# A change to a kernel

A Trainium2 kernel in Tile. Each change is traced through the code before it is run; then its result is given, and at the end why.

## The reference

~~~python
import jax, jax.numpy as jnp
from jax import lax
import numpy as np
D_MODEL = 2048
BATCH = 1
SEQ = 512
DEPTH = 1
HEAD_DIM = 128
N_HEADS_A = D_MODEL // 256
N_KV_A = max(1, N_HEADS_A // 4)
N_HEADS_B = D_MODEL // 256
GRID_W = 64
NA_ROWS = 8
NA_COLS = 16
Q_BLOCK = 128
ROPE_THETA = 10000.0
ROPE_AXIS_DIM = HEAD_DIM // 2
D_FF = -(-(8 * D_MODEL) // (3 * 256)) * 256
NORM_EPS = 1e-6
IN_SPLITS = (
    N_HEADS_A * HEAD_DIM,
    N_KV_A * HEAD_DIM,
    N_KV_A * HEAD_DIM,
    N_HEADS_B * HEAD_DIM,
    N_HEADS_B * HEAD_DIM,
    N_HEADS_B * HEAD_DIM,
    D_MODEL,
    D_MODEL,
)
D_IN = sum(IN_SPLITS)
kernel_name = "hybrid_gqa_natten_gated_encoder_block"
def rms_norm(x, w):
    xf = x.astype(jnp.float32)
    y = xf * lax.rsqrt(jnp.mean(xf * xf, axis=-1, keepdims=True) + NORM_EPS)
    return (y * w.astype(jnp.float32)).astype(x.dtype)
def axial_rope_tables(S):
    t = jnp.arange(S, dtype=jnp.int32)
    row = (t // GRID_W).astype(jnp.float32)
    col = (t % GRID_W).astype(jnp.float32)
    inv = ROPE_THETA ** (-jnp.arange(0, ROPE_AXIS_DIM, 2, dtype=jnp.float32) / ROPE_AXIS_DIM)
    ang = jnp.concatenate([row[:, None] * inv[None], col[:, None] * inv[None]], axis=-1)
    return jnp.cos(ang), jnp.sin(ang)
def apply_rope(x, cos, sin):
    xf = x.astype(jnp.float32).reshape(*x.shape[:-1], HEAD_DIM // 2, 2)
    x0, x1 = xf[..., 0], xf[..., 1]
    c = cos[None, :, None, :]
    s = sin[None, :, None, :]
    out = jnp.stack([x0 * c - x1 * s, x0 * s + x1 * c], axis=-1)
    return out.reshape(x.shape).astype(x.dtype)
def global_gqa(q, k, v):
    B, S, HQ, hd = q.shape
    KVH = k.shape[2]
    G = HQ // KVH
    nb = S // Q_BLOCK
    scale = hd ** -0.5
    qb = q.reshape(B, nb, Q_BLOCK, KVH, G, hd).transpose(1, 0, 2, 3, 4, 5)
    def one_block(qblk):
        s = jnp.einsum('bqkgd,bskd->bkgqs', qblk, k).astype(jnp.float32) * scale
        p = jax.nn.softmax(s, axis=-1).astype(v.dtype)
        return jnp.einsum('bkgqs,bskd->bqkgd', p, v)
    o = lax.map(one_block, qb)
    return o.transpose(1, 0, 2, 3, 4, 5).reshape(B, S, HQ * hd)
def neighbourhood_attention(q, k, v, rpb):
    B, S, H, hd = q.shape
    rows = S // GRID_W
    kr = min(NA_ROWS, rows)
    nk = kr * NA_COLS
    nb = S // Q_BLOCK
    scale = hd ** -0.5
    t = jnp.arange(S, dtype=jnp.int32)
    r = t // GRID_W
    col = t % GRID_W
    rs = jnp.clip(r - kr // 2, 0, rows - kr)
    cs = jnp.clip(col - NA_COLS // 2, 0, GRID_W - NA_COLS)
    key_r = rs[:, None, None] + jnp.arange(kr, dtype=jnp.int32)[None, :, None]
    key_c = cs[:, None, None] + jnp.arange(NA_COLS, dtype=jnp.int32)[None, None, :]
    shape3 = (S, kr, NA_COLS)
    idx = (key_r * GRID_W + key_c).reshape(nb, Q_BLOCK, nk)
    rel_r = jnp.broadcast_to(key_r - r[:, None, None] + (NA_ROWS - 1), shape3).reshape(nb, Q_BLOCK, nk)
    rel_c = jnp.broadcast_to(key_c - col[:, None, None] + (NA_COLS - 1), shape3).reshape(nb, Q_BLOCK, nk)
    qb = q.reshape(B, nb, Q_BLOCK, H, hd).transpose(1, 0, 2, 3, 4)
    def one_block(args):
        qblk, ib, rr, rc = args
        kb = k[:, ib]
        vb = v[:, ib]
        bias = rpb[:, rr, rc].astype(jnp.float32)
        s = jnp.einsum('bqhd,bqnhd->bhqn', qblk, kb).astype(jnp.float32) * scale + bias[None]
        p = jax.nn.softmax(s, axis=-1).astype(v.dtype)
        return jnp.einsum('bhqn,bqnhd->bqhd', p, vb)
    o = lax.map(one_block, (qb, idx, rel_r, rel_c))
    return o.transpose(1, 0, 2, 3, 4).reshape(B, S, H * hd)
def setup_inputs(seed: int = 0) -> dict:
    key = jax.random.key(seed)
    ks = jax.random.split(key, 20)
    f32 = jnp.float32
    D = D_MODEL
    def w(k, shape, fan_in):
        return jax.random.normal(k, shape, f32) * (fan_in ** -0.5)
    def gain(k, shape):
        return 1.0 + 0.05 * jax.random.normal(k, shape, f32)
    return {
        "x": jax.random.normal(ks[0], (BATCH, SEQ, D), f32),
        "c": jax.random.normal(ks[1], (BATCH, D), f32),
        "w_ada": w(ks[2], (DEPTH, D, 6 * D), D) * 0.5,
        "b_ada": 0.02 * jax.random.normal(ks[3], (DEPTH, 6 * D), f32),
        "norm1_w": gain(ks[4], (DEPTH, D)),
        "w_in": w(ks[5], (DEPTH, D, D_IN), D),
        "q_norm_w": gain(ks[6], (DEPTH, HEAD_DIM)),
        "k_norm_w": gain(ks[7], (DEPTH, HEAD_DIM)),
        "nat_rpb": 0.1 * jax.random.normal(ks[8], (DEPTH, N_HEADS_B, 2 * NA_ROWS - 1, 2 * NA_COLS - 1), f32),
        "w_oa": w(ks[9], (DEPTH, N_HEADS_A * HEAD_DIM, D), N_HEADS_A * HEAD_DIM),
        "w_ob": w(ks[10], (DEPTH, N_HEADS_B * HEAD_DIM, D), N_HEADS_B * HEAD_DIM),
        "w_out": w(ks[11], (DEPTH, D, D), D),
        "norm2_w": gain(ks[12], (DEPTH, D)),
        "w_ffn_gate": w(ks[13], (DEPTH, D, D_FF), D),
        "w_ffn_up": w(ks[14], (DEPTH, D, D_FF), D),
        "w_ffn_down": w(ks[15], (DEPTH, D_FF, D), D_FF),
        "final_w": gain(ks[16], (D,)),
    }
def reference(x, c, w_ada, b_ada, norm1_w, w_in, q_norm_w, k_norm_w, nat_rpb,
              w_oa, w_ob, w_out, norm2_w, w_ffn_gate, w_ffn_up, w_ffn_down, final_w):
    B, S, D = x.shape
    cos, sin = axial_rope_tables(S)
    offs = np.cumsum(IN_SPLITS)[:-1].tolist()
    c_act = jax.nn.silu(c)
    for l in range(DEPTH):
        mod = c_act @ w_ada[l] + b_ada[l]
        sh1, sc1, g1, sh2, sc2, g2 = [m[:, None, :] for m in jnp.split(mod, 6, axis=-1)]
        h = rms_norm(x, norm1_w[l]) * (1.0 + sc1) + sh1
        proj = h @ w_in[l]
        qa, ka, va, qb, kb, vb, ga, gb = jnp.split(proj, offs, axis=-1)
        qa = qa.reshape(B, S, N_HEADS_A, HEAD_DIM)
        ka = ka.reshape(B, S, N_KV_A, HEAD_DIM)
        va = va.reshape(B, S, N_KV_A, HEAD_DIM)
        qa = apply_rope(rms_norm(qa, q_norm_w[l]), cos, sin)
        ka = apply_rope(rms_norm(ka, k_norm_w[l]), cos, sin)
        ya = global_gqa(qa, ka, va)
        yb = neighbourhood_attention(
            qb.reshape(B, S, N_HEADS_B, HEAD_DIM),
            kb.reshape(B, S, N_HEADS_B, HEAD_DIM),
            vb.reshape(B, S, N_HEADS_B, HEAD_DIM),
            nat_rpb[l])
        merged = jax.nn.sigmoid(ga) * (ya @ w_oa[l]) + jax.nn.sigmoid(gb) * (yb @ w_ob[l])
        x = x + g1 * (merged @ w_out[l])
        h2 = rms_norm(x, norm2_w[l]) * (1.0 + sc2) + sh2
        ff = (jax.nn.silu(h2 @ w_ffn_gate[l]) * (h2 @ w_ffn_up[l])) @ w_ffn_down[l]
        x = x + g2 * ff
    return rms_norm(x, final_w)
_drawn_inputs = setup_inputs
def setup_inputs(seed=0):
    import zlib
    import numpy as np
    out = dict(_drawn_inputs(seed))
    spreads = {}
    factors = {'b_ada': 3.074,
     'norm1_w': 8.0,
     'q_norm_w': 8.0,
     'k_norm_w': 8.0,
     'nat_rpb': 8.0,
     'norm2_w': 3.782}
    for name, (base, spread) in spreads.items():
        noise = np.random.default_rng([zlib.crc32(name.encode()), seed]).standard_normal(out[name].shape)
        drawn = base * np.exp(spread * noise) if base else spread * noise
        out[name] = __import__('jax').numpy.asarray(drawn.astype(out[name].dtype))
    for name, factor in factors.items():
        out[name] = (out[name] * factor).astype(out[name].dtype)
    return out
~~~

## The kernel

This version passes the check below. Parts that the changes do not touch are left out, as marked.

~~~python
import collections
import functools
import itertools
from contextlib import ExitStack
import numpy as np
import concourse.bass as bass
import concourse.tile as tile
from concourse import mybir
from concourse._compat import with_exitstack
from concourse.masks import make_identity
F32 = mybir.dt.float32
F32R = mybir.dt.float32r
# ... lines 13 to 15 left out
P = 128
D = 2048
T = 512
NT = T // P
KT = D // P
HD = 128
GRID_W = 64
ROWS = T // GRID_W
WIN = 16
HALF = WIN // 2
DFF = 5632
FT = DFF // P
EPS = 1e-6
# ... lines 29 to 38 stand in the diff
def grid_order(a):
    n, d = a.shape
    return np.ascontiguousarray(a.reshape(GRID_W, ROWS, d).transpose(1, 0, 2)).reshape(n, d)
def ada_columns(w):
    both = np.stack([w[:, D:2 * D], w[:, :D]])
    return np.ascontiguousarray(both.reshape(2, D, KT, P).transpose(2, 0, 3, 1)).reshape(2 * D, D)
def rope_tables():
    t = np.arange(T)
    row = (t // GRID_W).astype(np.float32)
    col = (t % GRID_W).astype(np.float32)
    ax = HD // 2
    inv = (np.float32(10000.0) ** (-np.arange(0, ax, 2, dtype=np.float32) / np.float32(ax))).astype(np.float32)
    ang = np.concatenate([row[:, None] * inv[None], col[:, None] * inv[None]], axis=-1).astype(np.float32)
    cos = np.repeat(np.cos(ang).astype(np.float32), 2, axis=1)
    sin = np.repeat(np.sin(ang).astype(np.float32), 2, axis=1)
# ... lines 54 to 74 stand in the diff
    small = ctx.enter_context(tc.tile_pool(name="small", bufs=4))
    ps = ctx.enter_context(tc.tile_pool(name="ps", bufs=1, space=bass.MemoryType.PSUM))
    edge = ctx.enter_context(tc.tile_pool(name="edge", bufs=1, side="right"))
# ... lines 78 to 80 left out
    aside = tc.alloc_tile_pool(name="aside", bufs=2, side="right")
    wbufs = {"raw": 4, "w": 3, "at": 0}
    wq = None
    taken = collections.Counter()
    def buffer(tag, shape, dt, first, name=None):
        more = {"raw": 1, "whl": 2}[tag] if wq else 0
        taken[tag] += 1
        n = taken[tag] % (first + more)
        return (wp if n < first else wq).tile(shape, dt, tag=tag, name=name or tag, bufs=first if n < first else more)
    def restart():
        taken.update({t: -1 - taken[t] for t in ("raw", "whl")})
    def raw_tile(name="raw"):
        return buffer("raw", [P, 1024], F32, wbufs["raw"], name)
# ... lines 94 to 97 left out
    dram = ctx.enter_context(tc.tile_pool(name="dram", bufs=1, space=bass.MemoryType.DRAM))
    def bank(tag):
        return ps.tile([P, 512], F32, tag=tag, name=tag, bufs={"mm": 4, "S": 2, "T": 1, "Y": 1}[tag])
# ... lines 101 to 105 left out
    def split(hi, lo, src, eng=V):
        S.activation(hi, src, AF.Copy)
        eng.tensor_sub(lo, src, hi)
    def pair(pool, tag, width, bufs):
        return (pool.tile([P, width], F32R, tag=tag + "h", name=tag + "h", bufs=bufs),
                pool.tile([P, width], F32R, tag=tag + "l", name=tag + "l", bufs=bufs))
# ... lines 112 to 115 left out
    def unit(w, k0, nk, c0, ncol):
        raw = raw_tile()
        r3 = raw[:, :nk * ncol].rearrange("p (k n) -> p k n", k=nk)
        nc.sync.dma_start(r3, w[k0 * P:(k0 + nk) * P, c0:c0 + ncol].rearrange("(k p) n -> p k n", p=P))
        return raw[:, :nk * ncol], r3
    def wsplit(w, k0, nk, c0, ncol, eng=V):
        raw, _ = unit(w, k0, nk, c0, ncol)
        hi, lo = wtiles()
        split(hi[:, :nk * ncol], lo[:, :nk * ncol], raw, eng)
        v = lambda t: t[:, :nk * ncol].rearrange("p (k n) -> p k n", k=nk)
        return v(hi), v(lo)
    bg = []
    later = []
    soon = []
# ... lines 130 to 144 stand in the diff
        due = [f for n, f in soon if n <= 0]
        soon[:] = [(n - 1, f) for n, f in soon if n > 0]
        for f in due:
            f()
        if later:
# ... lines 150 to 156 stand in the diff
            try:
                next(bg[0])
            except StopIteration:
                bg.pop(0)
                advance()
    def form1(ws, c0, g, xs, banks, evac, eng=V):
        nk = 8 // g
        n = len(xs)
        for k0 in range(0, n, nk):
            m = min(nk, n - k0)
            for w, bs in zip(ws, banks):
                hi, lo = wsplit(w, k0, m, c0, g * P, eng)
                for kk in range(m):
                    xh, xl = xs[k0 + kk]
                    for j in range(g):
                        sl = slice(j * P, (j + 1) * P)
                        mm3(bs[j], hi[:, kk, sl], lo[:, kk, sl], xh, xl, k0 + kk == 0, k0 + kk == n - 1)
# ... lines 174 to 177 left out
    def form2(w, c0, xs, evac, r0=0, eng=V, tiles=range(NT), tags=("mm",) * NT):
        n = len(xs)
        banks = {i: bank(tags[i]) for i in tiles}
        for k0 in range(0, n, 2):
            m = min(2, n - k0)
            hi, lo = wsplit(w, r0 + k0, m, c0, 512, eng)
            for kk in range(m):
                xh, xl = xs[k0 + kk]
                for i in tiles:
                    sl = slice(i * P, (i + 1) * P)
# ... lines 188 to 200 left out
        V.scalar_tensor_tensor(r, t, 1.5, r, op0=ALU.add, op1=ALU.mult)
# ... lines 202 to 204 left out
        S.activation(junk, src, AF.Square, accum_out=acc)
    def row_rstd(acc):
        ssq = small.tile([P, 1], F32, tag="ssq", name="ssq")
        V.reduce_sum(ssq, acc, axis=AX.X)
        return rsqrt_mean(ssq, D, 1)
    p_x = tc.alloc_tile_pool(name="p_x", bufs=1, side="right")
    vrow = io.tile([P, 512], F32, tag="io", name="vrow")[:112, :P]
    row = lambda ap: ap.rearrange("o (k p) -> (o k) p", p=P)
# ... lines 213 to 226 left out
    with tc.high_priority():
        S.activation(cact, vps[:, 0:16], AF.Silu, bias=z)
# ... lines 229 to 237 left out
    accp = aside
    def ada_units(cols, w):
        nj = len(cols)
        nk = 1024 // (nj * w)
        for k0 in range(0, KT, nk):
            raw = raw_tile()
            r4 = raw.rearrange("p (k c n) -> p k c n", k=nk, c=nj)
            for j, col in enumerate(cols):
                src = w_ada[k0 * P:(k0 + nk) * P, col:col + w]
# ... lines 247 to 262 stand in the diff
        V.tensor_add(s[:, sl], y[:, :n], b_s[:, sl])
        V.tensor_add(t[:, sl], y[:, n:2 * n], b_t[:, sl])
        V.scalar_tensor_tensor(s[:, sl], s[:, sl], 1.0, nw[:, sl], op0=ALU.add, op1=ALU.mult)
    def ada_mod(sh, sc, k0, n, to):
        for acc in ada_acc((sc + k0 * P, sh + k0 * P), n * P):
            if acc is None:
                yield
        def total():
            y = bank(mod["bank"])
            for j in range(2 * n):
                nc.tensor.matmul(y[:, j:j + 1], acc[:, j * P:(j + 1) * P], ones[:, 0:1], start=True, stop=True)
            ada_done(y, k0, n, *to)
        soon.append((1, total))
    def ada_gate(col, q, dst):
        for acc in ada_acc((col + q * 512,), 512):
            if acc is None:
                yield
        def total():
            y = bank(mod["bank"])
            nc.tensor.matmul(y, ones, acc[:, :512], start=True, stop=True)
            o = io.tile([P, 512], F32, tag="io", name="ada_o")
            nc.sync.dma_start(o[0:1, :], b_ada[:, col + q * 512:col + (q + 1) * 512])
            V.tensor_add(o[0:1, :], o[0:1, :], y[0:1, :])
            nc.sync.dma_start(dst[q], o[0:1, :])
        soon.append((1, total))
# ... lines 288 to 306 left out
    turn = itertools.cycle("SST")
# ... lines 308 to 334 left out
    sg_b = [dram.tile([P, T], F32, name=f"sgb{j}") for j in range(KT)]
    kv_b = [bank("mm") for _ in range(NT)]
    hT = []
    sn = const.tile([P, KT], F32, name="sn")
    V.scalar_tensor_tensor(sn, b_sc1, 1.0, n1, op0=ALU.add, op1=ALU.mult)
    def ada1_part(k, j, y):
        raw = p_x.tile([P, D], F32, tag="raw", name="raw", bufs=3)
        (nc.sync if 2 * k + j < 3 else nc.gpsimd).dma_start(raw, ada1_w[(2 * k + j) * P:(2 * k + j + 1) * P, :])
        V.scalar_tensor_tensor(raw, raw, 1.0, call, op0=ALU.mult, op1=ALU.mult, accum_out=y)
# ... lines 344 to 352 left out
    def features(k0, k1):
        with tc.high_priority():
            for k in range(k0, k1):
                hf = io.tile([P, T], F32, tag="io", name="hf")
                V.scalar_tensor_tensor(hf, xnT[k], s1[:, k:k + 1], r, op0=ALU.mult, op1=ALU.mult)
                hT.append(pair(p_h, f"h{k}", T, 1))
                hi, lo = hT[k]
                S.activation(hi, hf, AF.Identity, bias=t1[:, k:k + 1])
                V.scalar_tensor_tensor(lo, hf, t1[:, k:k + 1], hi, op0=ALU.add, op1=ALU.subtract)
    A_ENDS, B_ENDS = (0, 1, 2, 4, 8, 12, 16), (0, 2, 6, 10, 14, 16)
    GROUPS = ((QA, q_acc, A_ENDS), (GA, g_acc[:4], A_ENDS), (GA + 512, g_acc[4:8], B_ENDS), (GA + 1024, g_acc[8:], B_ENDS))
    ada1_part(0, 0, p_x.tile([P, 24], F32, tag="first", name="ada_y", bufs=1)[:, 0:1])
    r = token_rstd()
    ada1_part(0, 1, p_x.tile([P, 24], F32, tag="second", name="ada_y", bufs=1)[:, 0:1])
    g1_d, g2_d = ([dram.tile([1, 512], F32, name=f"g{n}d{q}") for q in range(4)] for n in (1, 2))
    mods.extend(ada_mod(3 * D, 4 * D, k, 2, (s2, b_sc2, n2, t2, b_sh2)) for k in range(0, KT, 2))
    mods.extend(ada_gate(2 * D, q, g1_d) for q in range(4))
    mods.extend(ada_gate(5 * D, q, g2_d) for q in range(4))
    for k1 in range(1, KT + 1):
        features(k1 - 1, k1)
        if k1 <= 2 or k1 % 2 == 0:
            a0 = k1 - (1 if k1 <= 2 else 2)
            ks = range(a0, k1)
            hi, lo = wsplit(w_in, a0, len(ks), KA, 512)
            for k in ks:
                for i in range(NT):
                    sl = slice(i * P, (i + 1) * P)
                    nc.tensor.matmul(kv_b[i], hT[k][0][:, sl], hi[:, k - a0], start=k == 0, stop=False)
                    nc.tensor.matmul(kv_b[i], hT[k][0][:, sl], lo[:, k - a0], start=False, stop=False)
                for i in range(NT):
                    sl = slice(i * P, (i + 1) * P)
                    nc.tensor.matmul(kv_b[i], hT[k][1][:, sl], hi[:, k - a0], start=False, stop=k == KT - 1)
# ... lines 385 to 389 left out
        for c0, accs, ends in GROUPS:
# ... lines 391 to 394 left out
            for k in range(a0, k1, 2):
                m = min(2, k1 - k)
                hi, lo = wsplit(w_in, k, m, c0, 512)
                ws.update({k + e: (hi[:, e], lo[:, e]) for e in range(m)})
            for i, acc in enumerate(accs):
                sl = slice(i * P, (i + 1) * P)
                b = bank(next(turn))
                for k in range(a0, k1):
                    (wh, wl), (hh, hl) = ws[k], hT[k]
                    if accs is q_acc:
                        mm3(b, hh[:, sl], hl[:, sl], wh, wl, k == a0, k == k1 - 1)
                    else:
                        mm3(b, wh[:, sl], wl[:, sl], hh, hl, k == a0, k == k1 - 1)
                if a0 == 0:
                    S.activation(acc, b, AF.Copy)
# ... lines 410 to 416 stand in the diff
    for j in range(12):
        nc.sync.dma_start(sg_a[j], g_acc[j])
# ... lines 419 to 425 stand in the diff
    def gates(dst, base, j0, j1, eng=V):
        for j in range(j0, j1, 2):
            form1([w_in], base + j * P, 2, hT, [[bank("mm"), bank("mm")]], keep_gate(dst[j:]), eng)
    p_a = tc.alloc_tile_pool(name="p_a", bufs=1, side="right")
    nc.sync.dma_start(rp, rope.rearrange("p (i s d) -> p i s d", i=NT, s=2))
    nw = {}
    for nm, w in (("q", q_norm_w), ("k", k_norm_w)):
        nw[nm] = small.tile([P, HD], F32, tag=f"nw{nm}", name=f"nw{nm}", bufs=1)
        nc.sync.dma_start(nw[nm], w.partition_broadcast(P).rearrange("p o d -> p (o d)"))
    def head_ssq(src, nh, acc):
        for h in range(nh):
            junk = io.tile([P, 512], F32, tag="io", name="junk")[:, :HD]
            S.activation(junk, src[:, h * HD:(h + 1) * HD], AF.Square, accum_out=acc[:, h:h + 1])
    def norm_rope(src, nh, i, r, w, dst):
        n = nh * HD
        h3 = lambda a: a[:, :n].rearrange("p (h d) -> p h d", h=nh)
        bt = lambda a: a.unsqueeze(1).to_broadcast([P, nh, a.shape[1]])
        a, b, rot = (p_a.tile([P, 512], F32, tag="rt", name="rt", bufs=3) for _ in range(3))
        for h in range(nh):
# ... lines 445 to 458 left out
        for i, src in enumerate(srcs):
# ... lines 460 to 462 left out
    def normed(srcs, nh, w, dst):
        rs = rstds(srcs, nh)
        for i, r in enumerate(rs):
            norm_rope(srcs[i], nh, i, r, w, dst)
            yield
    def values():
        for i in range(NT):
            v = st(F32R)
            vA.append((v[:, :256], v[:, 256:]))
            split(*vA[i], kv[i][:, 256:])
# ... lines 473 to 475 left out
    q = pair(p_a, "q", 4 * T, 1)
    bg.extend([normed(kv, 2, nw["k"], kT), normed(q_acc, 4, nw["q"], q), values()])
    q1 = [st(F32) for _ in range(NT)]
    mod["steps"] = 1
    form2(w_in, QA + 512, hT, lambda i, b: S.activation(q1[i], b, AF.Copy))
    mod["steps"] = 0
    while bg or soon:
# ... lines 483 to 491 stand in the diff
        V.tensor_scalar(mx, mx, -scale, None, op0=ALU.mult)
        e = pool.tile([P, 512], F32, tag="e", name="e", bufs=bufs)[:, :w]
        sm = small.tile([P, 1], F32, tag="sm", name="sm")
        S.activation(e, src, AF.Exp, bias=mx, scale=scale, accum_out=sm)
# ... lines 496 to 502 left out
    def att_a(h, q, j, kv):
        kh, kl = (t[:, kv * T:(kv + 1) * T] for t in kT)
        vs = slice(kv * HD, (kv + 1) * HD)
        pts = []
        for i in range(NT):
            if i % 2 == 0:
                pts.append(pair(p_a, "pt", 2 * T, 3))
            sl = slice(j * T + i * P, j * T + (i + 1) * P)
# ... lines 511 to 517 left out
            split(hi, lo, tp.rearrange("p (k q) -> p k q", k=NT))
        yb = bank("Y")
        for n, pt in enumerate(pts):
            ys = yb[:, n * 256:(n + 1) * 256]
            for k in range(NT):
                ks = slice(k * 256, (k + 1) * 256)
# ... lines 524 to 527 left out
    q = pair(p_a, "q", 4 * T, 1)
    bg.append(normed(q1, 4, nw["q"], q))
    gates(sg_a, GA, 12, 16)
    while bg or soon:
        pump()
    for h in range(4):
# ... lines 534 to 543 stand in the diff
    def half(t, n=2):
        return t.rearrange("p (a q n) -> p a q n", q=2, n=256) if n == 2 else t.rearrange("p (q n) -> p q n", q=2)
    def form_pool(name, side):
        return tc.alloc_tile_pool(name=name, bufs=1, side=side, reuse_waits="tile")
    def split7(parts, tiles, kinds):
        d = {}
        for (src, views), (hi, lo), rs in zip(parts, tiles, kinds):
            split(hi, lo, src)
# ... lines 552 to 554 left out
    def wforms(w, k0, c0, turned=False):
        rt = []
        for a in range(2):
            raw, r3 = unit(w, k0 + 2 * a, 2, c0, 512)
            rt.append((raw, r3[:, :, :256], r3[:, :, 256:]))
        (_, b11, b12), (r1, b21, b22) = rt
        ta = wq.tile([P, 1024], F32, tag="ta", name="ta", bufs=2)
        tb = wq.tile([P, 1024], F32, tag="tb", name="tb", bufs=1)
# ... lines 563 to 569 left out
        col = lambda e: lambda t: t.rearrange("p (q n) -> p q n", q=2)[:, :, e * 256:(e + 1) * 256]
# ... lines 571 to 574 left out
    def group7(wsrc, xs, order, dst, turned=False, after=None):
        bk = {r: bank(BANK[r]) for r in ORDER}
        for n, s in enumerate(order):
            w = wsrc(s)
            for r in ORDER:
                (wh, wl), (xh, xl) = w[r], xs[s][r]
                for q in range(2):
                    for c in range(2):
                        o = bk[r][:, c * 256:(c + 1) * 256]
                        cs = slice(c * P, (c + 1) * P)
# ... lines 585 to 610 left out
    wq = form_pool("wq", "right")
    x_in = [form_pool(f"x{s}", "left") for s in range(KT // 4)]
    c_in = form_pool("cin", "right")
# ... lines 614 to 620 stand in the diff
        sa0, sa1, sb0, sb1 = (half(t)[:, n] for t in (sa, sb) for n in range(2))
        V.tensor_add(sa0, a21, a22)
        V.tensor_sub(sa1, sa0, a11)
        V.tensor_sub(sb1, a12, sa1)
        V.tensor_sub(sb0, a11, a21)
        x56, x3 = pair(x_in[s], "x56", 1024, 1), pair(x_in[s], "x3", 512, 1)
        split(*x56, sa)
        split(*x3, sb[:, 512:])
        for q in range(2):
            split(*(t[:, 256:] for t in hT[4 * s + q]), sb[:, q * 256:(q + 1) * 256])
        plain = lambda j, t: tuple(Blocks([hT[4 * s + 2 * j + q][e][:, t * 256:(t + 1) * 256] for q in range(2)])
                                   for e in range(2))
        d = {1: plain(0, 0), 7: plain(0, 1), 2: plain(1, 0), 4: plain(1, 1), 3: tuple(half(t, 1) for t in x3)}
        d.update({r: tuple(half(t)[:, n] for t in x56) for n, r in enumerate((5, 6))})
        return d
    hx = {s: h_forms(s) for s in range(KT // 4)}
# ... lines 637 to 643 stand in the diff
        c = c_in.tile([P, 2048], F32, tag="c", name="cin", bufs=1)
        if turned:
            v = c.rearrange("p (t c n) -> p t c n", t=2, c=2)
            dst = [[v[:, t, :, f * 256:(f + 1) * 256] for f in range(2)] for t in range(2)]
        else:
            v = quads(c)
            dst = (v[:, 0, 0], v[:, 1, 0]), (v[:, 0, 1], v[:, 1, 1])
# ... lines 651 to 657 stand in the diff
    while soon:
        pump()
    wbufs["at"] = 0
# ... lines 661 to 664 left out
    wq = None
    restart()
    p_h.release()
# ... lines 668 to 695 stand in the diff
        pt = [t.rearrange("p (k q) -> p k q", k=NT) for t in pair(p_b, "pt", NT * T, 1)]
        for i in range(NT):
            sl = slice(i * P, (i + 1) * P)
            k0, k1 = KR[i]
            w = (k1 - k0) * P
            sc = bank("S")
            ks = slice(k0 * P, k1 * P)
            mm3(sc[:, :w], q[0][:, sl], q[1][:, sl], k[0][:, ks], k[1][:, ks], True, True)
            s = p_b.tile([P, 384], F32, tag="sb", name="sb", bufs=2)[:, :w]
            V.scalar_tensor_tensor(s, sc[:, :w], SCALE, bm[:, MS[i]:MS[i] + w], op0=ALU.mult, op1=ALU.add)
            e = softmax(p_b, s, 1.0, w, 3, True)
            tp = bank("T")
            for j in range(k1 - k0):
                nc.tensor.transpose(tp[:, j * P:(j + 1) * P], e[:, j * P:(j + 1) * P], ident)
            split(pt[0][:, k0:k1, sl], pt[1][:, k0:k1, sl], tp[:, :w].rearrange("p (k q) -> p k q", q=P))
        yb = bank("Y")
        qr = {0: (0, 2), 1: (0, 3), 2: (1, 4), 3: (2, 4)}
        for n, kk in enumerate((1, 2, 0, 3)):
            a, b = qr[kk]
            qs = slice(a * P, b * P)
# ... lines 716 to 729 stand in the diff
        def __getitem__(self, ix):
            t, c = divmod(ix[1].start // P, 2)
            return self.t[:, t, c * P:(c + 1) * P]
    def gated(src, out):
# ... lines 734 to 740 stand in the diff
        return evac
    src_a = [(t, j < 12) for j, t in enumerate(sg_a)]
    src_b = [(t, False) for t in sg_b[:8]]
    src_b += [(quads(group_d[GB + 1024 + g * 512])[:, a, :, q, :], False) for g in range(2) for a in range(2) for q in range(2)]
    yA = [attended(h, p_ya) for h in range(8)]
    ma = []
    for h in range(8):
        if h % 4 == 0:
            v = [loaded(group_d[VB + h // 4 * 512][:, i * 512:(i + 1) * 512], pair(p_b, "v", 512, NT)) for i in range(NT)]
        qh, kh = head(QB, h), head(KB, h)
        att_b(h, qh, kh, v, slice(h % 4 * HD, (h % 4 + 1) * HD))
        ma.append(p_ml.tile([P, 1024], F32, tag=f"m{h}l", name=f"ma{h}", bufs=1))
        form1([w_oa], h * 256, 2, yA, [[bank("mm"), bank("mm")]],
              gated(src_a[2 * h:], lambda j: ma[-1][:, j * 512:(j + 1) * 512]))
    p_ya.release()
    p_b.release()
    p_mh = tc.alloc_tile_pool(name="p_mh", bufs=1, side="left", reuse_waits="tile")
    gpool = tc.alloc_tile_pool(name="gpool", bufs=1, side="left", reuse_waits="tile")
    p_y = tc.alloc_tile_pool(name="p_y", bufs=1, side="right", reuse_waits="tile")
    gate = gpool.tile([P, D], F32, name="gate1")
    accp = gpool
# ... lines 762 to 768 stand in the diff
        form1([w_ob], n * 256, 2, yB, [[bank(tag), bank(tag)]], gated(src_b[2 * n:], lambda j: os[j]))
        for e in range(2):
            V.tensor_add(os[e], os[e], ma[n][:, e * 512:(e + 1) * 512])
        mx.append((p_mh.tile([P, 1024], F32R, tag=f"m{n}h", name=f"m{n}h", bufs=1),
                   p_ml.tile([P, 1024], F32R, tag=f"m{n}l", name=f"m{n}l", bufs=1)))
        for e in range(2):
            (mh, ml), o3 = (half(t)[:, :, e] for t in mx[n]), os[e].rearrange("p (t n) -> p t n", t=2)
            if n + 1 < KT // 2:
                split(mh, ml, o3)
# ... lines 778 to 782 left out
    aside.release()
    restart()
    wq = tc.alloc_tile_pool(name="wq", bufs=1, side="right", reuse_waits="tile")
    x2_d = dram.tile([P, NT, D], F32, name="x2d")
    p_r = tc.alloc_tile_pool(name="p_r", bufs=1, side="right", reuse_waits="tile")
    xc = {cc: p_r.tile([P, NT, 512], F32, tag=f"x{cc}", name=f"x{cc}") for cc in (3, 2)}
    xn = [None, None, xc[2], p_r.tile([P, NT, 512], F32, tag="n3", name="n3")]
    xc.update({cc: p_r.tile([P, NT, 512], F32, tag=f"x{cc}", name=f"x{cc}") for cc in (0, 1)})
# ... lines 791 to 797 left out
    for cc in range(4):
        later.extend([lambda: None] * (2 if cc == 0 else 3))
        later.append(functools.partial(load_x, cc))
    def residual(cc, g, ssq, eng, x, keep=None):
        cs = slice(cc * 512, (cc + 1) * 512)
# ... lines 803 to 823 left out
    turn = itertools.cycle("SST")
# ... lines 825 to 828 left out
    def h2_part(s, a, t):
        tp = bank(next(turn))
# ... lines 831 to 834 left out
        for q in range(2):
            k = 4 * s + 2 * a + q
            S.activation(feature(s, a, t)[:, q], tp[:, q * 256:(q + 1) * 256].rearrange("p (c n) -> p c n", c=2),
                         AF.Identity, scale=s2[:, k:k + 1], bias=t2[:, k:k + 1])
        split(*(quarter(h, t) for h in mx[2 * s + a]), feature(s, a, t))
    def first_half():
        for _ in range(4):
# ... lines 842 to 844 left out
                h2_part(s, a, 0)
                yield
    for cc in range(2):
# ... lines 848 to 857 stand in the diff
        w_out_pass(cc, (2, 3))
    while bg or soon:
# ... lines 860 to 862 left out
    def xsums(s, sa=None, sb=None):
        sa = sa or wq.tile([P, 1024], F32, tag="ta", name="sa", bufs=2)
        sb = sb or wq.tile([P, 1024], F32, tag="tb", name="sb", bufs=1)
# ... lines 866 to 872 left out
    def xforms(pool, s, sa, sb):
        blk = lambda w, n: w[:, n * 512:(n + 1) * 512].rearrange("p (q n) -> p q n", q=2)
        x56, x3 = pair(pool, "x56", 1024, 1), pair(pool, "x3", 512, 1)
        split(*x56, sa)
# ... lines 877 to 926 left out
    def ff_pair(unit_, a, hl, queue=nc.gpsimd):
        raw = raw_tile("ffr")
# ... lines 929 to 931 left out
    def first_pairs():
        early[0] = ff_pair(0, 0, [wq.tile([P, 1024], F32R, tag="ta", name=f"e0{t}", bufs=2) for t in "hl"], nc.sync)
        e1, _ = c_tile(F32R, "e1")
        early[1] = ff_pair(0, 1, [e1[:, :1024], e1[:, 1024:]], nc.sync)
    for n in range(FU):
        cs = []
        for w in (w_gate, w_up):
# ... lines 939 to 944 left out
            dst = (v[:, 0, 0], v[:, 1, 0]), (v[:, 0, 1], v[:, 1, 1])
# ... lines 946 to 953 left out
        for a in range(2):
            sl = slice(a * 1024, (a + 1) * 1024)
# ... lines 956 to 961 left out
    p_e = form_pool("p_e", "right")
# ... lines 963 to 967 left out
    def acc_tile():
        return p_e.tile([P, NT, 512], F32, tag="acc", name="acc", bufs=2)
# ... lines 970 to 989 left out
        sb = wq.tile([P, 1024], F32, tag="tb", name="sb", bufs=1)
# ... lines 991 to 996 left out
        for src, t, at, n, rs in ((o, low, 0, 1024, (2, 4)), (a11, low, 2048, 512, (1,)), (sb, big, 2048, 1024, (7, 3)),
                                  (sa, big, 0, 1024, (5, 6))):
# ... lines 999 to 1008 left out
        for _ in g:
            pass
    def down_group(cc, ss, cl, acc, behind, lead=(), stir=False):
        c0 = cc * 512
# ... lines 1013 to 1025 left out
        def plain(u):
            pairs = FF(u, cl[u], 0, u == 8)
            for e in range(2):
                hi, lo = wsplit(w_down, 4 * u + 2 * e, 2, c0, 512)
                for q in range(2):
                    xh, xl = pairs[2 * e + q]
                    for i in range(NT):
                        t, c = divmod(i, 2)
                        sl = slice(i * P, (i + 1) * P)
# ... lines 1035 to 1041 left out
        for u in ss:
            w = wforms(w_down, 4 * u, c0, True)
            for r in ORDER:
# ... lines 1045 to 1048 left out
                for q in range(2):
                    for c in range(2):
                        cs = slice(q * 256 + c * P, q * 256 + (c + 1) * P)
                        products(r, c, u, q == 1, xh[:, cs], xl[:, cs], wh[:, q], wl_[:, q])
# ... lines 1053 to 1055 left out
        a = [[acc[:, 2 * t:2 * t + 2, f * 256:(f + 1) * 256] for f in range(2)] for t in range(2)]
# ... lines 1057 to 1067 left out
        for u in tail:
            plain(u)
        with tc.high_priority():
# ... lines 1071 to 1077 stand in the diff
        nc.gpsimd.dma_start(acc_d[cc], o)
        if cc == 0:
# ... lines 1080 to 1087 stand in the diff
            if cc < 2 and u == 3:
                ahead[8][cc] = ff_pair(8, cc, place(1, cc, 0))
            if cc == 3 and u < 4:
                bg.append(sforms(u - 2, u + 4))
        return behind
    cl = {5: {a: ff_pair(5, a, place(0, a, 0)) for a in range(2)}}
    for cc in range(4):
        acc = acc_tile()
        nc.gpsimd.dma_start(acc, acc_d[cc])
        down_group(cc, (2, 3, 4), cl, acc, spare(cc), stir=cc == 0)
        nc.gpsimd.dma_start(acc_d[cc], acc)
    f0 = 40
    xr = p_e.tile([P, 3072 + 64], F32, tag="s23072", name="xr")
    xo = [xr[:, :2048].rearrange("p (i n) -> p i n", i=NT)]
    fl = p_e.tile([P, 4096 + 64], F32R, tag="s24096", name="fl")
# ... lines 1103 to 1133 left out
    for cc in range(4):
        cs = slice(cc * 512, (cc + 1) * 512)
        acc = acc_tile()
# ... lines 1137 to 1150 left out
    for cc in range(2, 4):
        wt = p_s.tile([P, 4096 + 64], F32R, tag=f"a{3 - cc}", name=f"w{cc}")
        hi, lo = (wt[:, 48 + e * 2048:48 + (e + 1) * 2048] for e in range(2))
        for k in range(0, 4, 2):
            raw, _ = unit(w_down, f0 + k, 2, cc * 512, 512)
            sl = slice(k * 512, (k + 2) * 512)
            split(hi[:, sl], lo[:, sl], raw)
        wl[cc] = [tuple(t[:, k * 512:(k + 1) * 512] for t in (hi, lo)) for k in range(4)]
    for i in range(NT):
        sl = slice(i * P, (i + 1) * P)
        for cc in range(4):
            b = bank("mm" if i or cc > 1 else "S")
            for k in range(4):
                mm3(b, xs[k][0][:, sl], xs[k][1][:, sl], *wl[cc][k], k == 0, k == 3)
            residual(cc, g2, sq3, V, lambda i, cc: x2[cc][:, i])(i, b)
            cs = slice(cc * 512, (cc + 1) * 512)
            V.tensor_mul(x2[cc][:, i], x2[cc][:, i], fw[:, cs])
        r = row_rstd(sq3[i])
        for cc in range(4):
            cs = slice(cc * 512, (cc + 1) * 512)
# ... lines 1171 to 1174 left out
            (nc.scalar if cc % 2 else nc.sync).dma_start(out[i * P:(i + 1) * P, cs], x2[cc][:, i])
    p_s.release()
    p_e.release()
    wq.release()
    io.release()
    wp.release()
def kernel(x, c, w_ada, b_ada, norm1_w, w_in, q_norm_w, k_norm_w, nat_rpb, w_oa, w_ob, w_out, norm2_w,
           w_ffn_gate, w_ffn_up, w_ffn_down, final_w):
# ... lines 1183 to 1201 stand in the diff
           for n, a in arrays.items()}
    out = nc.dram_tensor("out_0", (T, D), F32, kind="ExternalOutput").ap()
    with tile.TileContext(nc) as tc:
        encoder_block(tc, **aps, out=out)
    r = run_bass_kernel_spmd(nc, [{f"in_{n}": a for n, a in arrays.items()}], core_ids=[0])
    return grid_order(np.asarray(r.results[0]["out_0"]))[None]
~~~

## The check

Each version is built for the chip and then run in the instruction-level simulator with its race detector on. The run must end, and the outputs must be finite and agree with the reference within bounds. A version can fail by a data race, a semaphore race, a deadlock, NaN or inf, wrong values, a read of memory that it has not written, or a refusal by the build. The simulator fills memory that was never written with NaN and refuses most reads of bytes that still belong to an earlier tile. Tile gives a tile its slot at its first write; tiles of one tag take their slots in the order in which the code first writes them, while other ready work may be reordered; a deadlock over slots is found when the kernel is built. The race detector takes semaphore waits and drains, with what follows from them, as order. Queue order serves between TensorE's matmuls and transposes, except in the row-tile case below; on another engine it does not order a compute instruction's write after an earlier compute instruction's read, whatever the distance. It also counts as data races, when nothing orders them, two engines on one PSUM bank and 32-partition quadrant, reads included; two matmuls from different row tiles of one tiling mode into one bank and quadrant; and two Pool instructions in which different Q7 cores both read or both write the same 16 partitions, the cores being counted from each operand's start partition. A wait on an engine's compute instruction covers its earlier compute instructions. Most reads of SBUF or PSUM bytes last written under another tensor's name are refused, padding included.

## Change 1, to the kernel above

~~~diff
--- before.py
+++ after.py
@@ -29,10 +29,6 @@
 SCALE = HD ** -0.5
 NEG = -1.0e30
 QA, KA, VA, QB, KB, VB, GA, GB = 0, 1024, 1280, 1536, 2560, 3584, 4608, 6656
-RPB_R, RPB_C = 2 * ROWS - 1, 2 * WIN - 1
-TB_PAD = 240
-TB_LEN = 945
-TB_RUN = 720
 def token_order(a):
     n, d = a.shape
     return np.ascontiguousarray(a.reshape(ROWS, GRID_W, d).transpose(1, 0, 2)).reshape(n, d)
@@ -54,21 +50,21 @@
     sin[:, 0::2] *= -1.0
     both = np.concatenate([token_order(cos), token_order(sin)], axis=1)
     return np.ascontiguousarray(both.reshape(NT, P, 2 * HD).transpose(1, 0, 2)).reshape(P, NT * 2 * HD)
-def window_masks():
+def window_bias(rpb):
     def block(i, b0, b1):
-        m = np.full((P, (b1 - b0) * P), NEG, np.float32)
-        for p in range(P):
-            col = i * WIN + p // ROWS
-            cs = min(max(col - HALF, 0), GRID_W - WIN)
-            for kc in range((i + b0) * WIN, (i + b1) * WIN):
-                if cs <= kc < cs + WIN:
-                    o = (kc - (i + b0) * WIN) * ROWS
-                    m[p, o:o + ROWS] = 0.0
-        return m
-    return np.concatenate([block(1, -1, 2), block(0, 0, 2), block(NT - 1, -1, 1)], axis=1)
+        p = np.arange(P)[:, None]
+        o = np.arange((b1 - b0) * P)[None]
+        col, row = i * WIN + p // ROWS, p % ROWS
+        kc, kr = (i + b0) * WIN + o // ROWS, o % ROWS
+        cs = np.clip(col - HALF, 0, GRID_W - WIN)
+        seen = (cs <= kc) & (kc < cs + WIN)
+        r, c = kr - row + ROWS - 1, np.clip(kc - col + WIN - 1, 0, 2 * WIN - 2)
+        return np.where(seen, rpb[:, r, c], np.float32(NEG))
+    both = np.concatenate([block(1, -1, 2), block(0, 0, 2), block(NT - 1, -1, 1)], axis=2)
+    return np.ascontiguousarray(both).reshape(-1, both.shape[2])
 @with_exitstack
-def encoder_block(ctx: ExitStack, tc, xp, xT, c, w_ada, ada1_w, b_ada, norm1_w, w_in, q_norm_w, k_norm_w, tb,
-                  w_oa, w_ob, w_out, norm2_w, w_gate, w_up, w_down, final_w, rope, wmask, out):
+def encoder_block(ctx: ExitStack, tc, xp, xT, c, w_ada, ada1_w, b_ada, norm1_w, w_in, q_norm_w, k_norm_w, bias,
+                  w_oa, w_ob, w_out, norm2_w, w_gate, w_up, w_down, final_w, rope, out):
     nc = tc.nc
     V, S, G = nc.vector, nc.scalar, nc.gpsimd
     const = ctx.enter_context(tc.tile_pool(name="const", bufs=1))
@@ -130,15 +126,18 @@
     pace = {"steps": 1}
     paces = []
     mods = []
-    mod = {"steps": 0, "bank": "Y", "turn": itertools.cycle("V")}
+    mod = {"steps": 0, "bufs": 2, "due": 0, "bank": "Y"}
     def mod_step():
         while mods:
-            mod["eng"] = next(mod["turn"])
             try:
                 next(mods[0])
                 return
             except StopIteration:
                 mods.pop(0)
+                while len(soon) >= mod["bufs"]:
+                    soon.pop(0)[1]()
+                if len(mods) == 4:
+                    return
     def pump():
         if paces:
             pace["steps"] = paces.pop(0)
@@ -150,7 +149,9 @@
             later.pop(0)()
         for _ in range(pace["steps"]):
             advance()
-        for _ in range(mod["steps"]):
+        mod["due"] += mod["steps"]
+        while mod["due"] >= 1:
+            mod["due"] -= 1
             mod_step()
     def advance():
         if bg:
@@ -247,16 +248,16 @@
                 nc.sync.dma_start(r4[:, :, j], src.rearrange("(k p) n -> p k n", p=P))
             yield k0, raw
     def ada_acc(cols, w):
-        acc = accp.tile([P, 1024], F32, tag="acc", name="acc", bufs=2)
+        acc = accp.tile([P, 1024], F32, tag="mac", name="acc", bufs=mod["bufs"])
         n = len(cols) * w
         for k0, raw in ada_units(cols, w):
             for e in range(2):
                 sl = slice(e * n, (e + 1) * n)
                 S.activation((raw if k0 else acc)[:, sl], raw[:, sl], AF.Copy, scale=cact[:, k0 + e:k0 + e + 1])
             if k0:
-                (V if mod["eng"] == "V" else G).tensor_add(acc, acc, raw)
+                V.tensor_add(acc, acc, raw)
             yield None
-        G.tensor_add(acc[:, :n], acc[:, :n], acc[:, n:])
+        V.tensor_add(acc[:, :n], acc[:, :n], acc[:, n:])
         yield acc
     def ada_done(y, k0, n, s, b_s, nw, t, b_t):
         sl = slice(k0, k0 + n)
@@ -410,7 +411,7 @@
                 else:
                     V.tensor_add(acc, acc, b)
             if k1 >= 12:
-                for _ in range(2):
+                for _ in range(3):
                     mod_step()
         if k1 < KT:
             ada1(k1)
@@ -419,7 +420,7 @@
     p_x.release()
     def keep_gate(dst):
         def evac(w, j, b):
-            o = aside.tile([P, T], F32, tag="go", name="go")
+            o = aside.tile([P, T], F32, tag="as", name="go", bufs=4)
             S.activation(o, b, AF.Sigmoid)
             nc.sync.dma_start(dst[j], o)
         return evac
@@ -483,9 +484,9 @@
         pump()
     y_d = [dram.tile([P, T], F32, name=f"y{h}") for h in range(16)]
     def keep_y(h, yb):
-        o = aside.tile([P, T], F32, tag="y", name="yo")
+        o = aside.tile([P, T], F32, tag="as", name="yo", bufs=4)
         S.activation(o, yb, AF.Copy)
-        nc.sync.dma_start(y_d[h], o)
+        nc.scalar.dma_start(y_d[h], o)
     def softmax(pool, src, scale, w, bufs=2, on_act=False):
         mx = small.tile([P, 1], F32, tag="mx", name="mx")
         V.reduce_max(mx, src, axis=AX.X)
@@ -534,10 +535,7 @@
         att_a(4 + h, q, h, 1)
     p_a.release()
     p_q.release()
-    mod["steps"] = 2
-    gates(sg_b, GB, 0, 4)
-    mod["steps"] = 1
-    gates(sg_b, GB, 4, 8)
+    gates(sg_b, GB, 0, 8)
     ORDER = (1, 2, 3, 5, 6, 7, 4)
     HALVES = ((1,), (2, 3), (5, 6), (7, 4)), ((1,), (2, 4), (5, 6), (7, 3))
     BANK = {1: "mm", 2: "mm", 3: "mm", 5: "mm", 6: "S", 7: "S", 4: "Y"}
@@ -614,7 +612,7 @@
     def h_forms(s):
         raws = [raw_tile("hr") for _ in range(2)]
         for k in range(4):
-            G.tensor_add(raws[k // 2][:, k % 2 * 512:(k % 2 + 1) * 512], *hT[4 * s + k])
+            V.tensor_add(raws[k // 2][:, k % 2 * 512:(k % 2 + 1) * 512], *hT[4 * s + k])
         (a11, a21), (a12, a22) = ([r.rearrange("p (q t n) -> p t q n", q=2, t=2)[:, t] for t in range(2)] for r in raws)
         sa = wq.tile([P, 1024], F32, tag="ta", name="sa", bufs=2)
         sb = wq.tile([P, 1024], F32, tag="tb", name="sb", bufs=1)
@@ -637,7 +635,7 @@
     quads = lambda t: t.rearrange("p (a t q n) -> p a t q n", a=2, t=2, q=2)
     group_d = {c0: dram.tile([P, 2048], F32, name=f"in{c0}")
                for c0 in (*range(GB + 1024, GB + 2048, 512), *range(QB, GA, 512))}
-    mod.update(bank="T", turn=itertools.cycle("G"))
+    mod.update(bank="T", steps=0.5)
     def projected(c0):
         turned = VB <= c0 < GA
         wbufs["at"] = 48 if turned else 16
@@ -651,7 +649,7 @@
         group7(lambda s: wforms(w_in, 4 * s, c0, turned), hx, range(KT // 4), dst, turned, pump)
         if c0 >= GB:
             S.activation(c, c, AF.Sigmoid)
-        nc.sync.dma_start(group_d[c0], c)
+        (nc.scalar if c0 >= GB else nc.gpsimd).dma_start(group_d[c0], c)
     for c0 in (GB + 1024, GB + 1536, VB, QB, KB, VB + 512, QB + 512, KB + 512):
         projected(c0)
     mod.update(steps=0, bank="Y")
@@ -668,28 +666,19 @@
     p_ml = tc.alloc_tile_pool(name="p_ml", bufs=1, side="left", reuse_waits="tile")
     p_ya = tc.alloc_tile_pool(name="p_ya", bufs=1, side="left", reuse_waits="tile")
     p_b = tc.alloc_tile_pool(name="p_b", bufs=1, side="right", reuse_waits="tile")
+    def loaded(src, dst, halves=False):
+        r = aside.tile([P, T], F32, tag="as", name="ld", bufs=4)
+        nc.gpsimd.dma_start(r.rearrange("p (t n) -> p t n", t=2) if halves else r, src)
+        split(*dst, r)
+        return dst
     def attended(h, pool):
         y = pair(pool, f"y{h % 8}", T, 1)
-        yr = raw_tile("yr")[:, :T]
-        nc.sync.dma_start(yr, y_d[h])
-        split(*y, yr)
-        return y
-    msk = p_b.tile([P, 7 * P], F32, name="msk")
-    nc.sync.dma_start(msk, wmask)
+        return loaded(y_d[h], y)
     KR = [(0, 2), (0, 3), (1, 4), (2, 4)]
     MS = [3 * P, 0, 0, 5 * P]
     def bias_of(h):
-        raw = p_b.tile([P, 768], F32, tag="braw", name="braw", bufs=1)[:, :TB_RUN]
-        for cc in range(WIN):
-            o = (WIN - 1 - cc) * RPB_R
-            nc.sync.dma_start(raw[cc * ROWS:(cc + 1) * ROWS, :], tb[h * ROWS:(h + 1) * ROWS, o:o + TB_RUN])
         bm = p_b.tile([P, 7 * P], F32, tag="bm", name="bm", bufs=2)
-        r3 = raw.rearrange("p (c r) -> p c r", r=RPB_R)
-        for o, b0, nb in ((0, 0, 3), (3, 1, 2), (5, 0, 2)):
-            sl = slice(o * P, (o + nb) * P)
-            G.tensor_add(bm[:, sl].rearrange("p (c r) -> p c r", r=ROWS),
-                         r3[:, b0 * WIN:(b0 + nb) * WIN, :ROWS],
-                         msk[:, sl].rearrange("p (c r) -> p c r", r=ROWS))
+        nc.gpsimd.dma_start(bm, bias[h * P:(h + 1) * P, :])
         return bm
     def att_b(h, q, k, v, vs):
         bm = bias_of(h)
@@ -716,14 +705,9 @@
             mm3(yb[:, qs], v[kk][0][:, vs], v[kk][1][:, vs], pt[0][:, kk, qs], pt[1][:, kk, qs],
                 n == 0, n == NT - 1, skip_group_check=True)
         keep_y(8 + h, yb)
-    def loaded(src, dst, shape=None):
-        r = p_b.tile([P, T], F32, tag="ld", name="ld", bufs=3)
-        nc.sync.dma_start(r if shape is None else r.rearrange("p (t n) -> p t n", t=2), src)
-        split(*dst, r)
-        return dst
     def head(c0, h):
         a, q = divmod(h % 4, 2)
-        return loaded(quads(group_d[c0 + h // 4 * 512])[:, a, :, q, :], pair(p_b, "qk", T, 4), 2)
+        return loaded(quads(group_d[c0 + h // 4 * 512])[:, a, :, q, :], pair(p_b, "qk", T, 6), True)
     class Tokens:
         def __init__(self, t):
             self.t = t
@@ -734,7 +718,7 @@
         def evac(w, j, b):
             g = io.tile([P, T], F32, tag="io", name="g")
             ap, raw_gate = src[j]
-            nc.sync.dma_start(g if len(ap.shape) == 2 else g.rearrange("p (t n) -> p t n", t=2), ap)
+            nc.gpsimd.dma_start(g if len(ap.shape) == 2 else g.rearrange("p (t n) -> p t n", t=2), ap)
             if raw_gate:
                 S.activation(g, g, AF.Sigmoid)
             V.tensor_mul(out(j), g, b)
@@ -762,7 +746,7 @@
     yB = [attended(8 + h, p_y) for h in range(8)]
     mx = []
     turn = itertools.cycle(("mm", "mm", "S"))
-    mod.update(steps=1, turn=itertools.cycle("V"))
+    mod["steps"] = 1
     for n in range(KT // 2):
         tag = next(turn)
         os = [p_y.tile([P, T], F32, tag="o", name="o", bufs=4) for _ in range(2)]
@@ -848,10 +832,11 @@
         w_out_pass(cc, range(NT))
     for cc in (2, 3):
         w_out_pass(cc, (0, 1))
-    while mods or soon:
-        mod_step()
+    mod.update(steps=0, due=0)
+    while len(mods) > 4 or soon:
+        if len(mods) > 4:
+            mod_step()
         pump()
-    mod["steps"] = 0
     norm((0, 1))
     bg.append(first_half())
     for cc in (2, 3):
@@ -1071,7 +1056,10 @@
             for (t, f), r in (((0, 0), 2), ((0, 1), 3), ((1, 0), 4), ((1, 1), 0)):
                 V.tensor_add(a[t][f], a[t][f], p[r])
     xs = FF(0, early, 48)
+    accp = p_e
+    mod.update(steps=2, bufs=1)
     for cc in range(4):
+        mod["bank"] = "mm" if cc % 2 else "Y"
         o = acc_tile()
         form2(w_down, cc * 512, xs, lambda i, b: S.activation(o[:, i], b, AF.Copy), r0=0,
               tags=("S", "S", "T", "Y") if cc % 2 else ("mm",) * NT)
@@ -1080,8 +1068,9 @@
             xs.pairs.pop(0)
             xs.pairs.pop(1)
             bg.extend(sforms(j, 2 + j) for j in range(3))
-    while bg:
+    while bg or mods or soon:
         pump()
+    mod["steps"] = 0
     ahead = {8: {}}
     def spare(cc):
         def behind(u):
@@ -1183,19 +1172,13 @@
     import concourse.bacc as bacc
     from concourse.bass_utils import run_bass_kernel_spmd
     f = np.ascontiguousarray
-    nh = nat_rpb.shape[1]
-    flat = np.asarray(nat_rpb)[0].transpose(0, 2, 1).reshape(nh, -1)
-    tb = np.zeros((nh, ROWS, TB_LEN), nat_rpb.dtype)
-    for r in range(ROWS):
-        tb[:, r, TB_PAD - 7 + r:TB_PAD - 7 + r + RPB_R * RPB_C] = flat
-    tb = tb.reshape(nh * ROWS, TB_LEN)
     arrays = {
         "xp": token_order(np.asarray(x)[0]), "xT": f(token_order(np.asarray(x)[0]).T), "c": f(c),
         "w_ada": f(w_ada[0]), "ada1_w": ada_columns(np.asarray(w_ada)[0]), "b_ada": f(b_ada),
-        "norm1_w": f(norm1_w), "w_in": f(w_in[0]), "q_norm_w": f(q_norm_w), "k_norm_w": f(k_norm_w), "tb": tb,
+        "norm1_w": f(norm1_w), "w_in": f(w_in[0]), "q_norm_w": f(q_norm_w), "k_norm_w": f(k_norm_w), "bias": window_bias(np.asarray(nat_rpb)[0]),
         "w_oa": f(w_oa[0]), "w_ob": f(w_ob[0]), "w_out": f(w_out[0]), "norm2_w": f(norm2_w),
         "w_gate": f(w_ffn_gate[0]), "w_up": f(w_ffn_up[0]), "w_down": f(w_ffn_down[0]), "final_w": f(final_w),
-        "rope": rope_tables(), "wmask": window_masks(),
+        "rope": rope_tables(),
     }
     nc = bacc.Bacc("TRN2", target_bir_lowering=False, num_devices=1, dynamic_dma_scratch_size=1024)
     aps = {n: nc.dram_tensor(f"in_{n}", a.shape, mybir.dt.from_np(a.dtype), kind="ExternalInput").ap()
~~~

### Trace

1. The diff, in order.
- Constants `RPB_*`, `TB_*` and `window_masks` go; `window_bias(rpb)` builds a host table `bias`.
- `mod` gets `bufs`, `due`; `mod_step` drains `soon` to below `bufs` and returns once when `len(mods) == 4`; `pump` accumulates fractional steps.
- `ada_acc`: tag "mac", `bufs=mod["bufs"]`, adds on V only.
- Three `mod_step()` calls per late group instead of two.
- `go`, `yo`, `ld` share tag "as" in `aside`, 4 slots; the `keep_y` store moves to the scalar queue.
- `gates(sg_b, GB, 0, 8)` with mod steps 0; `h_forms` sums on V; projected: steps 0.5, bank "T"; group stores on scalar/gpsimd.
- `loaded` defined earlier, `msk` and `braw` gone, `bm` one DMA, "qk" 6 slots.
- w_ob phase: steps 1. The loop after the w_out passes stops at 4 mods. The last 4 (g2) run with `accp = p_e`, `bufs=1`, steps 2, bank "Y" or "mm".
- `kernel` passes `bias`, and no `wmask` or `tb`.

2. Is `window_bias` right in shape and value? `block(1,-1,2)` gives 384 columns, the others 256 each: 896 = 7*P. `rpb[:, r, c]` is [8,128,w]. The reshape gives [1024, 896], and `bias[h*P:(h+1)*P, :]` matches `bm`. r = kr-row+7 lies in 0..14 and c is clipped to 0..30, with unseen places replaced by NEG. For S=512 there are 8 rows and kr=8, so every row is seen. `MS = [384,0,0,640]` fits the block order. The dtype stays float32. Correct.

3. Does the "as" ring deadlock? Each tile is written, used and dropped within one call (`o` stored, `r` split). Four slots of 2 KiB replace "go" and "y" of 2×2 KiB each, so `aside` keeps 16 KiB. In `p_b`, msk 3.5, braw 3 and ld 6 KiB go, and two more slots of "qkh" and "qkl" add 8 KiB: smaller. The q and k pairs take 2 of 6 per head. No cycle.

4. Does `V.tensor_add(raws..., *hT[...])` hold up? It has two SBUF F32R inputs starting at partition 0 and an F32 output. That is legal on VectorE, and Tile supplies the waits.

5. Can "mac" slots lock? With `bufs` 2, `soon` is cut to at most one entry before the next accumulator starts: the pending one plus the new one make two slots. With `bufs` 1, `while len(soon) >= 1` issues the total before the next first write. That closes the slot order.

6. When does each modulation finish? Both `ada_mod` (2 columns × 256) and `ada_gate` (512) have nk = 2, so 8 yields each. There are 8 `ada_mod`, 4 g1 and 4 g2 generators. g1 quarter q is generator 8+q. Its last unit is step 72+8q, and its final add and `soon.append` come at the next step.
 - Late groups: k1=12 serves two groups, k1=14 two, k1=16 four; 8×3 = 24 steps.
 - `form2` for q1, with one pump per chunk (that line is left out): 8, giving 32.
 - Gates now add 0 where the old code added 16+8.
 - Projected: 8 groups, 4 values of s each. At one pump per s (call left out), 32 pumps × 0.5 = 16, giving 48.
 - w_ob loop: 8 `form1`, 8 heads in chunks of 4, two pumps each: 16, giving 64.

7. Check of that count on the old code: 16+8+24+32+16 = 96 steps at the start of w_out, exactly the 12 generators before g2. The four w_out passes of 8 pumps bring 128, all sixteen. The assumed pump counts fit the passing version.

8. Is g1 ready in the new version? At the start of w_out 64 steps are done, which covers the units of the eight `ada_mod` only. Pass cc=0 runs steps 65 to 72, the units of g1 quarter 0. Its final add falls at step 73, the first pump of pass cc=1. `soon.append((1, total))` then lets the total issue two pumps later, at about pump 11. The DMA `nc.sync.dma_start(dst[q], o[0:1, :])` is the only printed writer of `g1_d[0]`. The residual evacuation of cc=0 comes after pump 8 and needs gate columns 0:512. The lines that load `gate` from `g1_d` are left out, but any load serving that residual precedes the write in program order. Tile can only order a read after writes already traced, so no wait would repair this.

9. Does another pump count rescue it? Quarter 3 finishes at step 97, and its write must be traced before its first read. With two pumps per s in `group7`, w_out starts at 80 and ends at 112. Step 97 takes the `len(mods) == 4` return, but that return acts only at the transition. Steps 98 to 112 go on into g2 generators with `accp = gpool`, leaving one suspended with its accumulator there. It would be resumed only after `accp = p_e`, when `gpool` has very likely been released (that line is left out). Only a total of almost exactly 97 escapes both.

10. The loop `while len(mods) > 4 or soon` stands after `w_out_pass(cc, (0, 1))` for cc 2 and 3. Any g1 quarter it finishes is too late for those evacuations.

11. The late g2 phase: "mac" 4 KiB in `p_e`, bank "Y" when `form2` uses "mm", and "mm" when it uses S, S, T, Y. The banks are consistent. The sum for `p_e` cannot be formed from the printed lines.

12. Weighing: tables, rings and banks hold. The likely fault is the schedule of g1: on the counts that fit the old code, `g1_d[0]` is read before anything has written it. The alternative count leaves an accumulator in a freed pool. The first is a read of memory not holding the tile's data, with NaN the nearest rival form. The forecast rests on pump placements that are left out, so it stays uncertain.

Verdict before the run: it reads memory that it has not written, or goes out of bounds (chance of passing: 42 in 100).

### Result

The version produced NaN or inf.

~~~text
NonfiniteError: g1d0_308 has 65536 nan elements, 100%
~~~

## Trying a fix

Step 8 found it. `g1d0` is the tile `g1_d[0]`; it holds only 512 elements, so the message's 65536 is likely its read broadcast to 128 partitions. The generator order lets the write come late. Queueing g1 first supplies the earlier writes and keeps the new pacing; `s2` and `t2` are needed only after the first four w_out passes.

~~~diff
--- before.py
+++ after.py
@@ -367,6 +367,6 @@
     ada1_part(0, 1, p_x.tile([P, 24], F32, tag="second", name="ada_y", bufs=1)[:, 0:1])
     g1_d, g2_d = ([dram.tile([1, 512], F32, name=f"g{n}d{q}") for q in range(4)] for n in (1, 2))
+    mods.extend(ada_gate(2 * D, q, g1_d) for q in range(4))
     mods.extend(ada_mod(3 * D, 4 * D, k, 2, (s2, b_sc2, n2, t2, b_sh2)) for k in range(0, KT, 2))
-    mods.extend(ada_gate(2 * D, q, g1_d) for q in range(4))
     mods.extend(ada_gate(5 * D, q, g2_d) for q in range(4))
     for k1 in range(1, KT + 1):
~~~

The four g1 quarters now take steps 1 to 32 and close by step 33, at the start of the projected groups, so every row of `g1_d` is written before w_out. The eight `ada_mod` generators end at step 97, in the loop before `norm((0, 1))` and `first_half`. Slot and bank totals stay. The risks are an earlier left-out use of `s2`, a pump count that starts g2 in `gpool`, and a space total of `p_e` that the NaN hid. Chance of passing: 77 in 100.

The patched version passed the check.

The run confirms that queueing g1 first clears the NaN and hides no second fault; the patched version was not run on a chip. It cures the order and gives up no part of the change. The pump counts, the broadcast read and the claim that `s2` and `t2` are needed only after the first four w_out passes rest partly on left-out lines. `mod_step` still lets a further call start g2 in `gpool`, should the pumps before the loop increase.

## Why change 1 failed

The code decides the case: Tile can make a read wait only for writes already traced, so a write traced later gives the earlier read nothing to wait for. Before the change, 96 steps by the start of w_out kept the g1 writes ahead of their reads. A chip would read leftover DRAM bytes as the gate, so it would be harmed too.

The trace in hindsight. Step 8 decided it. The run showed this as NaN, the form that step 12 called "the nearest rival form", rather than as a refused read.

Step 9 is false in "Only a total of almost exactly 97 escapes both": quarter 3's `total` fires two pumps after step 97, and the pump between has already begun a g2 generator, so no total short of one that ends all sixteen generators escapes both.

Steps 6 to 9 rested on left-out pump placements; the named tile settles that g1 quarter 0 was late, not the exact counts. Step 9's second fault, a g2 accumulator left in `gpool`, did not arise on these counts; in the patched version 64 + 32 = 96 steps also stop short of g2, and the pass fits that.

To carry over. When a change thins or reorders background generators that the main code pumps, count the steps up to each consumer and check that the DRAM write is traced before its first read, since Tile orders a read only after writes already traced.
